# A change to a kernel

A Trainium2 kernel in Tile for eight cores. Each change is traced through the code before it is run; then its result is given, and at the end why.

## The inputs

From the reference program:

~~~python
D_MODEL = 1024
BATCH = 1
SEQ = 256
DEPTH = 2
GROUP_HEADS = 4
HEAD_DIM = 64
GROUP_WIDTH = GROUP_HEADS * HEAD_DIM
N_GROUPS = 4
D_MIX = N_GROUPS * GROUP_WIDTH
BLOCK = 128
RET_CHUNK = 128
MLA_Q_RANK = 256
MLA_KV_RANK = 128
MLA_NOPE = 64
MLA_ROPE = 32
MLA_V = 64
ROPE_BASE = 10000.0
FORGET_BIAS_INIT = 4.0
PEER_HEADS = 8
PEER_KEYS = 128
PEER_EXPERTS = PEER_KEYS * PEER_KEYS
PEER_HALF = 128
PEER_QDIM = 2 * PEER_HALF
PEER_TOPK = 16
PEER_CHUNK = 128
EPS = 1e-6
IN_SPLITS = (GROUP_WIDTH,) * 4 + (GROUP_WIDTH,) * 3 + (GROUP_HEADS,) + (GROUP_WIDTH,) * 3 + (MLA_Q_RANK, MLA_KV_RANK, MLA_ROPE)
D_IN = sum(IN_SPLITS)
kernel_name = 'hybrid_ret_fox_sb_mla_peer'
_drawn_inputs = setup_float32
def setup_float32(seed: int = 0) -> dict:
    key = jax.random.key(0)
    ks = jax.random.split(key, 16)
    f32 = jnp.float32
    def normal(k, shape, scale):
        return jax.random.normal(k, shape, f32) * scale
    def gain(k, shape):
        return 1.0 + 0.02 * jax.random.normal(k, shape, f32)
    return {
        'x': normal(ks[0], (BATCH, SEQ, D_MODEL), 1.0),
        'norm_mix': gain(ks[1], (DEPTH, D_MODEL)),
        'w_in': normal(ks[2], (DEPTH, D_MODEL, D_IN), D_MODEL ** -0.5),
        'b_forget': FORGET_BIAS_INIT + 0.5 * jax.random.normal(ks[3], (DEPTH, GROUP_HEADS), f32),
        'norm_cq': gain(ks[4], (DEPTH, MLA_Q_RANK)),
        'norm_ckv': gain(ks[5], (DEPTH, MLA_KV_RANK)),
        'w_uq': normal(ks[6], (DEPTH, MLA_Q_RANK, GROUP_HEADS * (MLA_NOPE + MLA_ROPE)), MLA_Q_RANK ** -0.5),
        'w_ukv': normal(ks[7], (DEPTH, MLA_KV_RANK, GROUP_HEADS * (MLA_NOPE + MLA_V)), MLA_KV_RANK ** -0.5),
        'head_gain': gain(ks[8], (DEPTH, D_MIX)),
        'w_out': normal(ks[9], (DEPTH, D_MIX, D_MODEL), D_MIX ** -0.5),
        'norm_ffn': gain(ks[10], (DEPTH, D_MODEL)),
        'w_query': normal(ks[11], (DEPTH, D_MODEL, PEER_HEADS * PEER_QDIM), D_MODEL ** -0.5),
        'sub_keys': normal(ks[12], (DEPTH, PEER_HEADS, 2, PEER_KEYS, PEER_HALF), PEER_HALF ** -0.5),
        'expert_u': normal(ks[13], (DEPTH, PEER_EXPERTS, D_MODEL), D_MODEL ** -0.5),
        'expert_v': normal(ks[14], (DEPTH, PEER_EXPERTS, D_MODEL), PEER_HEADS ** -0.5),
        'norm_final': gain(ks[15], (D_MODEL,)),
    }
def setup_float32(seed=0):
    import zlib
    import numpy as np
    out = dict(_drawn_inputs(seed))
    spreads = {}
    factors = {'norm_cq': 3.09, 'norm_final': 2.886}
    for name, (base, spread) in spreads.items():
        noise = np.random.default_rng([zlib.crc32(name.encode()), seed]).standard_normal(out[name].shape)
        drawn = base * np.exp(spread * noise) if base else spread * noise
        out[name] = __import__('jax').numpy.asarray(drawn.astype(out[name].dtype))
    for name, factor in factors.items():
        out[name] = (out[name] * factor).astype(out[name].dtype)
    return out
def setup_inputs():
    return {k: jnp.asarray(v).astype(jnp.bfloat16) for k, v in setup_float32(0).items()}
~~~

## The kernel

This version passes the check below. Parts that the changes do not touch are left out, as marked.

~~~python
import numpy as np
import ml_dtypes
import concourse.bass as bass
from concourse import mybir
from concourse.kernels.custom_comms.mesh import tile_mesh_allgather_device, tile_mesh_alltoall_device
BF = mybir.dt.bfloat16
F32 = mybir.dt.float32
F16 = mybir.dt.float16
I32 = mybir.dt.int32
ACT = mybir.ActivationFunctionType
OP = mybir.AluOpType
AX = mybir.AxisListType
RG = [list(range(8))]
# ... lines 14 to 16 left out
BIG = -1e30
NC_ = 54
RQ, RK, RV, RGT, FQ, FK, FV, FF, SQ, SK, SV, CQ, CKV, KR = (
# ... lines 20 to 58 left out
        st = np.where(rel > 0, 0.0, BIG).astype(f32).reshape(2, 128, 128).transpose(1, 0, 2).reshape(128, 256)
# ... lines 60 to 65 left out
    ident = np.eye(128, dtype=f32)
    kp = np.arange(128)
    uneg = np.where(kp[:, None] >= kp[None, :], -1.0, 0.0).astype(f32)
    kd = np.zeros((128, 256), f32)
    kd[64:128] = r32
    code = (63 - np.arange(NC_)).astype(f32)
# ... lines 72 to 85 left out
def kernel(tc, ins, outs):
    nc = tc.nc
    V, S, G, T, SY = nc.vector, nc.scalar, nc.gpsimd, nc.tensor, nc.sync
# ... lines 89 to 93 left out
    pid = nc.partition_id()
    hd = pid // 2
# ... lines 96 to 103 left out
        tc.manual_schedule(engines={E.PE, E.Activation, E.DVE, E.SP}),
    ):
        def ps(shape, dt=F32):
            return pp.tile(shape, dt, tag="ps", name="ps")
        def f1(name):
            return kp.tile([128, 256], F32, name=name, tag="f1", bufs=6)
# ... lines 110 to 112 left out
        vr = cp.tile([22, 128], BF, name="vr")
# ... lines 114 to 117 left out
        ident, fold_a, fold_d, iota = cb[:, 0:128], cb[:, 128:256], cb[:, 256:384], cb[:, 384:512]
        uneg_b = cb[:, 512:640]
        code1, code2 = cb[:, 640:640 + NC_], cb[:, 640 + NC_:640 + 2 * NC_]
        bfg = cp.tile([1, 2], BF, name="bfg")
        pf = cp.tile([128, 512], F32, name="pf")
        decay, ropeQ, ropeQD = pf[:, 0:256], pf[:, 256:384], pf[:, 384:512]
        cf = cp.tile([128, 512], F32, name="cf")
        ropeK, ropeKD = cf[:, 0:256], cf[:, 256:512]
# ... lines 126 to 146 stand in the diff
            t["kBC"] = wp.tile([128, 8, 128], BF, name="kBC")
            t["cD"] = wp.tile([128, 8, 416], BF, name="cD")
            t["v"] = wp.tile([128, 8, 256], BF, name="vw")
            t["qA"] = wp.tile([128, 8, 128], BF, name="qA")
            t["qBC"] = wp.tile([128, 8, 128], BF, name="qBC")
            t["misc"] = wp.tile([128, 8, 128], BF, name="miscw")
            t["ff"] = wp.tile([128, 8, 4], BF, name="ffw")
            t["uq"] = wp.tile([128, 2, 128], BF, name="uqw")
            t["ukv"] = wp.tile([128, 128], BF, name="ukvw")
            return t
        def win_loads(l, t):
            w = ins["w_in"][l].rearrange("(k p) c -> p k c", p=128)
            def col(dst, base):
                return lambda: slow(SY.dma_start(dst, w[:, :, bass.ds(hd * 64 + base, 64)]))
            def misc():
                SY.dma_start(t["ff"][:], w[:, :, FF:FF + 4])
            def up():
                SY.dma_start(t["uq"][:, :, 0:96], ins["w_uq"][l].rearrange("(c p) f -> p c f", p=128))
                SY.dma_start(t["ukv"][:], ins["w_ukv"][l])
            return [lambda: SY.dma_start(t["cD"][:, 0:4, :], w[:, 0:4, CQ:CQ + 416]),
# ... lines 167 to 174 stand in the diff
            eng.tensor_copy(t["misc"][:, :, 64:96], t["cD"][:, :, 384:416])
            eng.tensor_copy(t["misc"][:, :, 96:112], t["cD"][:, :, 400:416])
            eng.tensor_copy(t["misc"][:, :, 112:128], t["cD"][:, :, 384:400])
            eng.tensor_copy(t["misc"][:, :, 0:1], t["ff"][:, :, bass.ds(hd, 1)])
        def rot_up(t, eng):
            eng.tensor_copy(t["uq"][:, :, 96:112], t["uq"][:, :, 80:96])
            eng.tensor_copy(t["uq"][:, :, 112:128], t["uq"][:, :, 64:80])
        def rot_qk(t, eng):
            for n in ("kA", "qA"):
                eng.tensor_copy(t[n][:, :, 64:96], t[n][:, :, 32:64])
                eng.tensor_copy(t[n][:, :, 96:128], t[n][:, :, 0:32])
        def load_wout(l):
            wo = wp.tile([128, 2, 4, 128], BF, name="wo")
# ... lines 188 to 191 left out
        def load_wq(l):
            wq = wp.tile([128, 8, 256], BF, name="wq")
# ... lines 194 to 198 left out
        def make_keyT(ky):
# ... lines 200 to 202 left out
            keyT = wp.tile([128, 256], F32, name="keyT", bufs=2)
            V.tensor_copy(keyT[:], kt_ps[:])
            return keyT
        chain = {"n": 0, "last": []}
        def slow(d):
            n = chain["n"]
            if n and len(chain["last"]) >= n:
                tc.add_manual_dep(d.ins, chain["last"][-n], mybir.DependencyInfo(
# ... lines 211 to 213 left out
        class Experts:
# ... lines 215 to 218 left out
            def u_dma(self, n):
                for m in range(self.nd, min(16, self.nd + n)):
                    self.un[m] = sp.tile([128, 1024], BF, name="un")
                    slow(SY.dma_start(self.un[m][:], ins["expert_u"][self.l, m * 128:m * 128 + 128, :]))
                self.nd = min(16, self.nd + n)
            def u_tr(self, n, engines="AV"):
                for m in range(self.nt, min(16, self.nt + n)):
                    tp = ps([128, 1024], BF)
# ... lines 227 to 233 stand in the diff
                self.nt = min(16, self.nt + n)
            def step(self, n, engines="AV"):
                for _ in range(n):
                    self.u_tr(1, engines)
                    self.u_dma(1)
            def v_dma(self, n):
                if self.v is None:
                    self.v = wp.tile([128, 16, 1024], BF, name="vexp")
                for m in range(self.nv, min(16, self.nv + n)):
                    slow(SY.dma_start(self.v[:, m, :], ins["expert_v"][self.l, m * 128:m * 128 + 128, :]))
                self.nv = min(16, self.nv + n)
        w = alloc_win()
# ... lines 246 to 257 stand in the diff
        ones_f = cp.tile([128, 128], F32, name="ones_f")
        V.memset(ones_f[:], 1.0)
        neg1_f = cp.tile([128, 128], F32, name="neg1_f")
        V.memset(neg1_f[:], -1.0)
        epst = cp.tile([128, 1], F32, name="epst")
        V.memset(epst[:], EPS)
        bfs = cp.tile([1, 2], F32, name="bfs")
        zcol = cp.tile([128, 4], F32, name="zcol")
# ... lines 266 to 268 left out
        ident_f = cp.tile([128, 128], F32, name="ident_f")
        V.tensor_copy(ident_f[:], ident)
        uneg = cp.tile([128, 128], F32, name="uneg")
        V.tensor_copy(uneg[:], uneg_b)
        iota_i = cp.tile([128, 128, 8], F16, name="iota_i")
        ix = cp.tile([128, 256], I32, name="ix")
        vec = cp.tile([128, 22], F32, name="vec")
        def rsq(out, ss, n, bias):
            S.activation(out, ss, ACT.Ln, bias=bias, scale=1.0 / n)
# ... lines 278 to 298 stand in the diff
            rsq(r[:], ss[:], 1024, epst[:])
            xq = kp.tile([128, 8, 128], F16, name="xq", tag="b2", bufs=4)
            V.tensor_copy(xq[:], X[:, :, bass.ds(own * 128, 128)])
            def projT(wt, rhs, n):
                p = ps([128, n])
                for k in range(8):
                    T.matmul(p[:], wt[:, k, :], rhs[:, k, :], start=(k == 0), stop=(k == 7))
                return p
# ... lines 307 to 319 left out
            ckv = kp.tile([128, 256], F16, name="ckv")
            V.tensor_tensor(ckv[:], p_ckv[:], rrep[:], OP.mult)
            sq = kp.tile([128, 256], F16, name="sq_kv")
            V.tensor_tensor(sq[:], ckv[:], ckv[:], OP.mult)
            cq = kp.tile([128, 2, 128], F16, name="cq")
# ... lines 325 to 330 left out
            T.matmul(p_s[:], ones_b[:], sq[:], start=True, stop=True)
            rkv = f1("rkv")
            rsq(rkv[:], p_s[:], 128, epst[:])
            p_sq = ps([128, 128])
            for c in range(2):
                T.matmul(p_sq[:], ones_b[:], sqq[:, c, :], start=(c == 0), stop=(c == 1))
# ... lines 337 to 342 stand in the diff
            G.tensor_tensor(krs[64:128, :], rrep[64:128, :], ropeKD[64:128, :], OP.mult)
            ropeKr = f1("ropeKr")
            G.tensor_tensor(ropeKr[:], ropeK, rrep[:], OP.mult)
            ropeQr = kp.tile([128, 128], F32, name="ropeQr")
            G.tensor_tensor(ropeQr[:], ropeQ, rqrep, OP.mult)
            kBC = kp.tile([128, 256], F16, name="kBCa")
# ... lines 349 to 357 stand in the diff
                for k in range(8):
# ... lines 359 to 439 stand in the diff
                    T.transpose(tp[:, b, :], e[:, b * 128:b * 128 + 128], ident_h[:])
# ... lines 441 to 479 stand in the diff
            S.activation(y[:, 0, :], O_a[:], ACT.Copy, scale=st[:, 4:5])
            yp = ps([128, 2, 128], F16)
# ... lines 482 to 491 left out
            tile_mesh_allgather_device(tc, yall[:], ysnd[:], "R p f -> S p R f", replica_groups=RG)
            bg(2)
            p = ps([128, 2, 128])
            n = 0
            for c in range(2):
                for h in range(4):
# ... lines 498 to 507 stand in the diff
            for b in range(2):
# ... lines 509 to 526 stand in the diff
            for b in range(2):
                for hf in range(2):
                    T.matmul(sc[:, b, hf, :], qT[:, hf, b * 128:b * 128 + 128], keyT[:, hf * 128:hf * 128 + 128], start=True, stop=True)
            act = kp.tile([128, 16, 256], F16, name="act")
            def mm1(m):
                p = ps([128, 2, 256])
                for i in range(2):
                    for k in range(8):
                        T.matmul(p[:, i, :], uT[:, m + i, k, :], hn[:, k, :], start=(k == 0), stop=(k == 7))
                return p
            def gelu(m, p):
                S.activation(act[:, m:m + 2, :], p[:], ACT.Gelu)
# ... lines 539 to 541 left out
            tidx = kp.tile([128, 2, 2, 16], I32, name="tidx")
            tif = kp.tile([128, 2, 2, 16], F32, name="tif")
            cs = kp.tile([128, 2, NC_], F32, name="cs")
# ... lines 545 to 547 left out
            gx = kp.tile([128, 2, NC_], F32, name="gx")
# ... lines 549 to 556 left out
            def rects(eng, dst, src, b):
                o = 0
                for (a0, a1, nb) in RECTS:
                    na = a1 - a0
                    eng.tensor_tensor(
                        dst[:, b, o:o + na * nb].rearrange("p (a c) -> p a c", a=na),
# ... lines 563 to 585 stand in the diff
            def third_level(b):
                tau = best[:, b, 15:16]
                V.scalar_tensor_tensor(kk[:, b, 0, :], cs[:, b, :], tau, ke[:, b, :], OP.is_ge, OP.mult)
                V.scalar_tensor_tensor(gx[:, b, :], gx[:, b, :], 0.5, code1, OP.mult, OP.add)
                V.scalar_tensor_tensor(kk[:, b, 1, :], cs[:, b, :], tau, gx[:, b, :], OP.is_ge, OP.mult)
# ... lines 591 to 607 left out
            gr = [None, None]
            def select(b):
                p = ps([128, 3, 16])
                lv = lall[b][:].rearrange("p h (k c) -> p (h k) c", c=3)
                for q in range(3):
                    T.matmul(p[:, q, :], lv[:, :, q], sel, start=True, stop=True)
# ... lines 614 to 638 stand in the diff
                    a = act[:, m:m + 4, b * 128:b * 128 + 128].rearrange("p i (r t) -> p i r t", r=8)
                    V.tensor_tensor(a, a, gv[:, m:m + 4], OP.mult)
            orc = [None, None]
            osum = [None, None]
            def mm2(b, between=None):
                osn = kp.tile([128, 1024], F16, name="osn", tag="b2", bufs=4)
                po = [ps([128, 512]) for _ in range(2)]
                for hf in range(2):
# ... lines 647 to 650 left out
                    else:
                        S.activation(osn[:, 512:768], po[1][:, 0:256], ACT.Copy)
                        if between is not None:
                            between()
                        V.tensor_copy(osn[:, 768:1024], po[1][:, 256:512])
                orc[b] = kp.tile([128, 8, 128], F16, name="orc", tag="b2", bufs=4)
                tile_mesh_alltoall_device(tc, orc[b][:], osn[:].rearrange("p (s d) -> p s d", s=8), replica_groups=RG)
            def reduce_x(b):
                p = ps([128, 128])
# ... lines 660 to 693 stand in the diff
        ss0 = kp.tile([128, 2], F32, name="ss0")
        junk = kp.tile([128, 1024], BF, name="junk", tag="b2", bufs=4)
        for b in range(2):
            S.activation(junk[:], x_nat[:, b, :], ACT.Square, accum_out=ss0[:, b:b + 1])
        tps = []
        for k2_ in range(0, 8, 4):
            tp = ps([128, 4, 256], BF)
            tps.append(tp)
        for b in range(2):
            for k in range(8):
                T.transpose(tps[k // 4][:, k % 4, b * 128:b * 128 + 128], x_nat[:, b, k * 128:k * 128 + 128], ident)
        vrp = ps([128, 8], BF)
        T.transpose(vrp[:], vr[0:8, :], ident[0:8, 0:8])
        V.tensor_copy(vec[:, 0:8], vrp[:])
# ... lines 708 to 727 stand in the diff
                    T.transpose(tp[:, b * 128:b * 128 + 128], x_own[:, b, :], ident)
                V.tensor_copy(xres[:], tp[:])
# ... lines 730 to 744 stand in the diff
                nxt["w"] = alloc_win()
                for f in win_loads(1, nxt["w"]):
                    f()
                nxt["wo"] = load_wout(1)
                nxt["wq"], nxt["ky"] = load_wq(1)
                nxt["ex"] = Experts(1)
                nxt["ex"].u_dma(5)
            elif n == 3:
                rot_misc(nxt["w"], V)
                rot_up(nxt["w"], V)
# ... lines 755 to 799 stand in the diff
~~~

## The check

Each version is built for the chip and then run in the instruction-level simulator with its race detector on. The run must end, and the outputs must be finite and agree with the reference within bounds. A version can fail by a data race, a semaphore race, a deadlock, NaN or inf, wrong values, a read of memory that it has not written, or a refusal by the build. The simulator fills memory that was never written with NaN and refuses most reads of bytes that still belong to an earlier tile. Tile gives a tile its slot at its first write; tiles of one tag take their slots in the order in which the code first writes them, while other ready work may be reordered; a deadlock over slots is found when the kernel is built.

## Change 1, to the kernel above

~~~diff
--- before.py
+++ after.py
@@ -126,21 +126,23 @@
         pb = cp.tile([128, 528], BF, name="pb")
         maskb, strictT, sel = pb[:, 0:256], pb[:, 256:512], pb[:, 512:528]
         x_own = cp.tile([128, 2, 128], BF, name="x_own")
-        def load_rows():
-            SY.dma_start(vr[12:16, :], ins["norm_cq"].rearrange("l (c p) -> (l c) p", p=128))
-            SY.dma_start(vr[16:18, :], ins["norm_ckv"][:, :])
-            SY.dma_start(bfg[:], ins["b_forget"].rearrange("l a -> a l"))
-            SY.dma_start(vr[8:9, :], ins["norm_mix"][1:2, bass.ds(pid * 128, 128)])
-            SY.dma_start(vr[9:11, :], ins["norm_ffn"][:, :])
-            SY.dma_start(vr[11:12, :], ins["norm_final"].rearrange("(a p) -> a p", a=1))
-            for l in range(2):
-                for c in range(2):
-                    SY.dma_start(vr[18 + 2 * l + c:19 + 2 * l + c, :].rearrange("a (e d) -> a e d", e=2),
-                                 ins["head_gain"][l:l + 1, :].rearrange("a (e f) -> a e f", e=4)[:, 2 * c:2 * c + 2, bass.ds(hd * 64, 64)])
+        rows = [lambda: SY.dma_start(vr[12:16, :], ins["norm_cq"].rearrange("l (c p) -> (l c) p", p=128)),
+                lambda: SY.dma_start(vr[16:18, :], ins["norm_ckv"][:, :]),
+                lambda: SY.dma_start(bfg[:], ins["b_forget"].rearrange("l a -> a l")),
+                lambda: SY.dma_start(vr[8:9, :], ins["norm_mix"][1:2, bass.ds(pid * 128, 128)]),
+                lambda: SY.dma_start(vr[9:11, :], ins["norm_ffn"][:, :]),
+                lambda: SY.dma_start(vr[11:12, :], ins["norm_final"].rearrange("(a p) -> a p", a=1))]
+        def gain_row(l, c):
+            return lambda: SY.dma_start(vr[18 + 2 * l + c:19 + 2 * l + c, :].rearrange("a (e d) -> a e d", e=2),
+                                        ins["head_gain"][l:l + 1, :].rearrange("a (e f) -> a e f", e=4)[:, 2 * c:2 * c + 2, bass.ds(hd * 64, 64)])
+        rows += [gain_row(l, c) for l in range(2) for c in range(2)]
         def load_tables():
             SY.dma_start(cf[:], d_cf[:, :])
+            rows.pop(0)()
             SY.dma_start(pf[:], d_pf[bass.ds(pid, 1), :, :].rearrange("a p f -> (a p) f"))
+            rows.pop(0)()
             SY.dma_start(pb[:], d_pb[bass.ds(pid, 1), :, :].rearrange("a p f -> (a p) f"))
+            rows.pop(0)()
         def alloc_win():
             t = {}
             t["kA"] = wp.tile([128, 8, 128], BF, name="kA")
@@ -167,8 +169,8 @@
                     lambda: SY.dma_start(t["cD"][:, 4:8, :], w[:, 4:8, CQ:CQ + 416]), misc,
                     col(t["kBC"][:, :, 0:64], FK), col(t["kBC"][:, :, 64:128], SK),
                     col(t["qBC"][:, :, 0:64], FQ), col(t["qBC"][:, :, 64:128], SQ),
-                    col(t["v"][:, :, 0:64], RV), col(t["v"][:, :, 64:128], FV), col(t["v"][:, :, 128:192], SV), up,
-                    col(t["kA"][:, :, 0:64], RK), col(t["qA"][:, :, 0:64], RQ),
+                    col(t["kA"][:, :, 0:64], RK), col(t["qA"][:, :, 0:64], RQ), up,
+                    col(t["v"][:, :, 0:64], RV), col(t["v"][:, :, 64:128], FV), col(t["v"][:, :, 128:192], SV),
                     col(t["v"][:, :, 192:256], RGT)]
         def rot_misc(t, eng):
             eng.memset(t["misc"][:, :, 0:64], 0.0)
@@ -227,7 +229,9 @@
                     for k in range(8):
                         T.transpose(tp[:, k * 128:k * 128 + 128], self.un[m][:, k * 128:k * 128 + 128], ident)
                     dst = self.uT[:, m].rearrange("p k e -> p (k e)")
-                    if engines[m % len(engines)] == "V":
+                    if engines[m % len(engines)] == "P":
+                        G.tensor_copy(dst, tp[:])
+                    elif engines[m % len(engines)] == "V":
                         V.tensor_copy(dst, tp[:])
                     else:
                         S.activation(dst, tp[:], ACT.Copy)
@@ -246,12 +250,15 @@
         lw = win_loads(0, w)
         for f in lw[0:3]:
             f()
-        load_rows()
         for f in lw[3:7]:
             f()
+            if rows:
+                rows.pop(0)()
         load_tables()
         for f in lw[7:]:
             f()
+            if rows:
+                rows.pop(0)()
         SY.dma_start(x_own[:], xsrc[:, :, bass.ds(pid * 128, 128)])
         ones_b = cp.tile([128, 128], BF, name="ones_b")
         V.memset(ones_b[:], 1.0)
@@ -278,21 +285,24 @@
             S.activation(out, out, ACT.Exp, scale=-0.5)
         def ln_exp_tables():
             S.preload_act_table_set("natural_log_exp_and_others")
-        def send_x(xres, gcol):
-            snd = kp.tile([128, 260], F16, name="snd", bufs=2)
-            rcv = kp.tile([128, 8, 260], F16, name="rcv", tag="rcv", bufs=2)
+        def send_x(xres, gcol, between=None):
+            snd = kp.tile([128, 256], F16, name="snd", bufs=2)
+            rcv = kp.tile([128, 8, 256], F16, name="rcv", tag="rcv", bufs=2)
             sq = f1("sqx")
+            V.tensor_scalar(snd[:], xres[:], vec[:, gcol:gcol + 1], None, OP.mult)
             S.activation(sq[:], xres[:], ACT.Square)
-            V.tensor_scalar(snd[:, 0:256], xres[:], vec[:, gcol:gcol + 1], None, OP.mult)
+            tile_mesh_allgather_device(tc, rcv[:], snd[:], "R p f -> S p R f", replica_groups=RG)
             p = ps([128, 2])
             for b in range(2):
                 T.matmul(p[:, b:b + 1], sq[:, b * 128:b * 128 + 128], ones_f[:, 0:1], start=True, stop=True)
-            V.tensor_copy(snd[:, 256:260].bitcast(F32), p[:])
-            tile_mesh_allgather_device(tc, rcv[:].bitcast(I32), snd[:].bitcast(I32), "R p f -> S p R f", replica_groups=RG)
-            return rcv
-        def sumsq(rcv):
+            s2 = kp.tile([128, 2], F32, name="s2", bufs=2)
+            r2 = kp.tile([128, 8, 2], F32, name="r2", bufs=2)
+            V.tensor_copy(s2[:], p[:])
+            tile_mesh_allgather_device(tc, r2[:].bitcast(I32), s2[:].bitcast(I32), "R p f -> S p R f", replica_groups=RG)
+            return rcv, r2
+        def sumsq(r2):
             ss = kp.tile([128, 2], F32, name="ssx", bufs=2)
-            V.tensor_reduce(ss[:], rcv[:, :, 256:260].bitcast(F32).rearrange("p r b -> p b r"), AX.X, OP.add)
+            V.tensor_reduce(ss[:], r2[:].rearrange("p r b -> p b r"), AX.X, OP.add)
             return ss
         def phase_a(l, X, ss, w, wo, xres, bg):
             r = kp.tile([128, 2], F32, name="rA")
@@ -337,6 +347,7 @@
             rcq = kp.tile([128, 128], F32, name="rcq")
             rsq(rcq[:], p_sq[:], 256, epst[:])
             p_qbc = projT(w["qBC"], xq, 128)
+            bg(3)
             ff = kp.tile([1, 3, 256], F32, name="ffrow", tag="ffrow")
             V.tensor_tensor(ff[:, 0, :], p_misc[0:1, :], rrep[0:1, :], OP.mult)
             krs = f1("krs")
@@ -349,9 +360,33 @@
             V.tensor_tensor(kBC[:], p_kbc[:], rrep[:], OP.mult)
             qBC = kp.tile([128, 128], F16, name="qBCa")
             V.scalar_tensor_tensor(qBC[:], p_qbc[:], 0.125, rqrep, OP.mult, OP.mult)
+            p_ka = projT(w["kA"], X, 256)
+            zc = ps([128, 2, 128])
+            T.matmul(zc[:].rearrange("p a b -> p (a b)"), ident, strictT, start=True, stop=False, skip_group_check=True)
+            for b in range(2):
+                T.matmul(zc[:, b, :], kBC[64:128, b * 128:b * 128 + 128], qBC[64:128, :], start=False, stop=False, skip_group_check=True)
+            zf = zc[:].rearrange("p a b -> p (a b)")
+            p_qa = projT(w["qA"], xq, 128)
             S.activation(ff[:, 1, :], ff[:, 0, :], ACT.Abs, bias=bfs[:, l:l + 1])
+            ab = f1("c_ab")
+            S.activation(ab[:], zf, ACT.Abs)
             S.activation(ff[:, 1, :], ff[:, 1, :], ACT.Exp, scale=-1.0)
+            S.activation(ab[:], ab[:], ACT.Exp, scale=-1.0)
+            S.activation(ab[:], ab[:], ACT.Ln, bias=1.0)
             S.activation(ff[:, 1, :], ff[:, 1, :], ACT.Ln, bias=1.0)
+            kD = kp.tile([128, 256], F16, name="kD")
+            ckvn = kp.tile([128, 256], F16, name="ckvn")
+            cqn = kp.tile([128, 2, 128], F16, name="cqn")
+            for c in range(2):
+                V.scalar_tensor_tensor(cqn[:, c, :], cq[:, c, :], vec[:, 12 + 2 * l + c:13 + 2 * l + c], rcq[:], OP.mult, OP.mult)
+            V.scalar_tensor_tensor(ckvn[:], ckv[:], vec[:, 16 + l:17 + l], rkv[:], OP.mult, OP.mult)
+            p_uq = ps([128, 128])
+            for c in range(2):
+                T.matmul(p_uq[:], w["uq"][:, c, :], cqn[:, c, :], start=(c == 0), stop=(c == 1))
+            p_kn = ps([64, 256])
+            T.matmul(p_kn[:], w["ukv"][:, 0:64], ckvn[:], start=True, stop=True)
+            qAp = kp.tile([128, 128], F16, name="qAp")
+            V.tensor_tensor(qAp[:], p_qa[:], ropeQr[:], OP.mult)
             vv = kp.tile([128, 2, 192], F16, name="vv")
             def value(b):
                 p = ps([128, 192])
@@ -359,81 +394,59 @@
                     T.matmul(p[:], X[:, k, b * 128:b * 128 + 128], w["v"][:, k, 0:192], start=(k == 0), stop=(k == 7))
                 return p
             pv = [value(0)]
-            zc = ps([128, 2, 128])
-            T.matmul(zc[:].rearrange("p a b -> p (a b)"), ident, strictT, start=True, stop=False, skip_group_check=True)
-            for b in range(2):
-                T.matmul(zc[:, b, :], kBC[64:128, b * 128:b * 128 + 128], qBC[64:128, :], start=False, stop=False, skip_group_check=True)
-            zf = zc[:].rearrange("p a b -> p (a b)")
-            pv.append(value(1))
-            ab = f1("c_ab")
-            S.activation(ab[:], zf, ACT.Abs)
-            S.activation(ab[:], ab[:], ACT.Exp, scale=-1.0)
-            S.activation(ab[:], ab[:], ACT.Ln, bias=1.0)
-            kD = kp.tile([128, 256], F16, name="kD")
-            ckvn = kp.tile([128, 256], F16, name="ckvn")
-            V.scalar_tensor_tensor(ckvn[:], ckv[:], vec[:, 16 + l:17 + l], rkv[:], OP.mult, OP.mult)
-            cqn = kp.tile([128, 2, 128], F16, name="cqn")
-            for c in range(2):
-                V.scalar_tensor_tensor(cqn[:, c, :], cq[:, c, :], vec[:, 12 + 2 * l + c:13 + 2 * l + c], rcq[:], OP.mult, OP.mult)
+            qDp = kp.tile([128, 128], F16, name="qDp")
+            V.scalar_tensor_tensor(qDp[:], p_uq[:], 96.0 ** -0.5, ropeQD, OP.mult, OP.mult)
+            spl = f1("c_sp")
+            V.scalar_tensor_tensor(spl[:], zf, 0.0, ab[:], OP.max, OP.add)
             V.tensor_scalar(ff[:, 2, :], ff[:, 0, :], bfs[:, l:l + 1], 0.0, OP.add, OP.min)
             V.tensor_tensor_scan(ff[:, 0, :], ff[:, 1, :], ff[:, 2, :], 0.0, OP.add, OP.subtract)
-            p_uq = ps([128, 128])
-            for c in range(2):
-                T.matmul(p_uq[:], w["uq"][:, c, :], cqn[:, c, :], start=(c == 0), stop=(c == 1))
-            p_kn = ps([64, 256])
-            T.matmul(p_kn[:], w["ukv"][:, 0:64], ckvn[:], start=True, stop=True)
-            spl = f1("c_sp")
-            V.scalar_tensor_tensor(spl[:], zf, 0.0, ab[:], OP.max, OP.add)
-            qDp = kp.tile([128, 128], F16, name="qDp")
-            V.scalar_tensor_tensor(qDp[:], p_uq[:], 96.0 ** -0.5, ropeQD, OP.mult, OP.mult)
+            S.activation(kD[0:64, :], p_kn[:], ACT.Copy)
             V.tensor_tensor(kD[64:128, :], p_misc[64:128, :], krs[64:128, :], OP.mult)
-            S.activation(kD[0:64, :], p_kn[:], ACT.Copy)
-            p_ka = projT(w["kA"], X, 256)
-            T.matmul(zc[:, 1, :], uneg[:], spl[:, 128:256], start=False, stop=False, skip_group_check=True)
-            T.matmul(zc[:, 0, :], neg1_f[:], spl[:, 128:256], start=False, stop=False, skip_group_check=True)
-            T.matmul(zc[:, 0, :], uneg[:], spl[:, 0:128], start=False, stop=True, skip_group_check=True)
             p_fd = ps([128, 128])
             T.matmul(p_fd[:], fold_d, qDp[:], start=True, stop=True)
             qD = kp.tile([128, 128], F16, name="qDa")
             S.activation(qD[:], p_fd[:], ACT.Copy)
+            p_fa = ps([128, 128])
+            T.matmul(p_fa[:], fold_a, qAp[:], start=True, stop=True)
+            qA = kp.tile([128, 128], F16, name="qAa")
+            S.activation(qA[:], p_fa[:], ACT.Copy)
+            kA = kp.tile([128, 256], F16, name="kAa")
+            V.tensor_tensor(kA[:], p_ka[:], ropeKr[:], OP.mult)
+            T.matmul(zc[:, 1, :], uneg[:], spl[:, 128:256], start=False, stop=False, skip_group_check=True)
+            T.matmul(zc[:, 0, :], neg1_f[:], spl[:, 128:256], start=False, stop=False, skip_group_check=True)
+            T.matmul(zc[:, 0, :], uneg[:], spl[:, 0:128], start=False, stop=True, skip_group_check=True)
+            sd = ps([128, 256])
+            T.matmul(sd[:], ident, maskb, start=True, stop=False)
+            T.matmul(sd[:], qD[:], kD[:], start=False, stop=True)
             sb = ps([128, 256])
             T.matmul(sb[:], ident, maskb, start=True, stop=False)
             T.matmul(sb[:], qBC[0:64, :], kBC[0:64, :], start=False, stop=False)
             T.matmul(sb[:], ones_f[0:1, :], ff[:, 0, :], start=False, stop=True)
-            for b in range(2):
-                S.activation(vv[:, b, :], pv[b][:], ACT.Copy, scale=r[:, b:b + 1])
-            p_qa = projT(w["qA"], xq, 128)
-            sd = ps([128, 256])
-            T.matmul(sd[:], ident, maskb, start=True, stop=False)
-            T.matmul(sd[:], qD[:], kD[:], start=False, stop=True)
             st = kp.tile([128, 20], F32, name="st")
             wc = kp.tile([128, 256], F16, name="c_w")
             S.activation(wc[:], zf, ACT.Exp)
+            V.tensor_reduce(st[:, 2:3], sd[:], AX.X, OP.max, negate=True)
             V.tensor_reduce(st[:, 1:2], sb[:], AX.X, OP.max, negate=True)
+            sa = ps([128, 2, 128])
+            for b in range(2):
+                T.matmul(sa[:, b, :], kA[:, b * 128:b * 128 + 128], qA[:], start=True, stop=True)
+            pv.append(value(1))
+            eD = kp.tile([128, 256], F16, name="sm_e", bufs=2)
+            S.activation(eD[:], sd[:], ACT.Exp, bias=st[:, 2:3], accum_out=zcol[:, 3:4])
             eB = kp.tile([128, 256], F16, name="sm_e", bufs=2)
             S.activation(eB[:], sb[:], ACT.Exp, bias=st[:, 1:2], accum_out=zcol[:, 1:2])
-            kA = kp.tile([128, 256], F16, name="kAa")
-            qAp = kp.tile([128, 128], F16, name="qAp")
-            V.tensor_tensor(qAp[:], p_qa[:], ropeQr[:], OP.mult)
-            V.tensor_reduce(st[:, 2:3], sd[:], AX.X, OP.max, negate=True)
-            eD = kp.tile([128, 256], F16, name="sm_e", bufs=2)
-            S.activation(eD[:], sd[:], ACT.Exp, bias=st[:, 2:3], accum_out=zcol[:, 3:4])
-            V.tensor_tensor(kA[:], p_ka[:], ropeKr[:], OP.mult)
-            p_fa = ps([128, 128])
-            T.matmul(p_fa[:], fold_a, qAp[:], start=True, stop=True)
+            wa = kp.tile([128, 256], F16, name="a_w")
+            V.tensor_tensor(wa[:], sa[:].rearrange("p a b -> p (a b)"), decay, OP.mult)
             p_g = ps([128, 64])
             for k in range(8):
                 T.matmul(p_g[:], xq[:, k, :], w["v"][:, k, 192:256], start=(k == 0), stop=(k == 7))
             p_vd = ps([128, 2, 64])
             for b in range(2):
                 T.matmul(p_vd[:, b, :], ckvn[:, b * 128:b * 128 + 128], w["ukv"][:, 64:128], start=True, stop=True)
-            qA = kp.tile([128, 128], F16, name="qAa")
-            S.activation(qA[:], p_fa[:], ACT.Copy)
+            S.activation(vv[:, 0, :], pv[0][:], ACT.Copy, scale=r[:, 0:1])
+            V.tensor_scalar(vv[:, 1, :], pv[1][:], r[:, 1:2], None, OP.mult)
             vD = kp.tile([128, 2, 64], F16, name="vD")
             S.activation(vD[:], p_vd[:], ACT.Copy)
-            O = ps([128, 4, 64])
-            for b in range(2):
-                T.matmul(O[:, 2, :], wc[:, b * 128:b * 128 + 128], vv[:, b, 128:192], start=(b == 0), stop=(b == 1))
             def tr_e(e):
                 tp = ps([128, 2, 128], F16)
                 for b in range(2):
@@ -441,39 +454,37 @@
                 eT = kp.tile([128, 2, 128], F16, name="sm_eT", bufs=2)
                 V.tensor_copy(eT[:], tp[:])
                 return eT
+            eDT = tr_e(eD)
+            O = ps([128, 4, 64])
+            for b in range(2):
+                T.matmul(O[:, 0, :], wa[:, b * 128:b * 128 + 128], vv[:, b, 0:64], start=(b == 0), stop=(b == 1))
             eBT = tr_e(eB)
             for b in range(2):
-                T.matmul(O[:, 1, :], eBT[:, b, :], vv[:, b, 64:128], start=(b == 0), stop=(b == 1))
-            eDT = tr_e(eD)
-            sa = ps([128, 2, 128])
-            for b in range(2):
-                T.matmul(sa[:, b, :], kA[:, b * 128:b * 128 + 128], qA[:], start=True, stop=True)
-            for b in range(2):
-                T.matmul(O[:, 3, :], eDT[:, b, :], vD[:, b, :], start=(b == 0), stop=(b == 1))
-            wa = kp.tile([128, 256], F16, name="a_w")
-            V.tensor_tensor(wa[:], sa[:].rearrange("p a b -> p (a b)"), decay, OP.mult)
+                T.matmul(O[:, 2, :], wc[:, b * 128:b * 128 + 128], vv[:, b, 128:192], start=(b == 0), stop=(b == 1))
             g = kp.tile([128, 4, 64], F32, name="gate", tag="f1", bufs=6)
             V.tensor_scalar(g[:, 0, :], p_g[:], rq[:], None, OP.mult)
             V.tensor_scalar(g[:, 1, :], g[:, 0, :], -80.0, None, OP.max)
+            S.activation(g[:, 2, :], g[:, 1, :], ACT.Exp, scale=-1.0)
             osq = f1("osq")
-            S.activation(osq[:, 128:192], O[:, 2, :], ACT.Square, accum_out=st[:, 10:11])
-            S.activation(g[:, 2, :], g[:, 1, :], ACT.Exp, scale=-1.0)
-            for b in range(2):
-                T.matmul(O[:, 0, :], wa[:, b * 128:b * 128 + 128], vv[:, b, 0:64], start=(b == 0), stop=(b == 1))
-            bg(1)
-            V.tensor_scalar(g[:, 2, :], g[:, 2, :], 1.0, None, OP.add)
             O_a = kp.tile([128, 64], F32, name="O_a")
             V.tensor_reduce(st[:, 3:4], O[:, 0, :], AX.X, OP.add)
-            S.activation(osq[:, 64:128], O[:, 1, :], ACT.Square, accum_out=st[:, 9:10])
-            S.activation(osq[:, 192:256], O[:, 3, :], ACT.Square, accum_out=st[:, 11:12])
-            V.reciprocal(g[:, 3, :], g[:, 2, :])
+            for b in range(2):
+                T.matmul(O[:, 3, :], eDT[:, b, :], vD[:, b, :], start=(b == 0), stop=(b == 1))
+            for b in range(2):
+                T.matmul(O[:, 1, :], eBT[:, b, :], vv[:, b, 64:128], start=(b == 0), stop=(b == 1))
+            S.activation(osq[:, 128:192], O[:, 2, :], ACT.Square, accum_out=st[:, 10:11])
             V.tensor_scalar(st[:, 3:4], st[:, 3:4], 1.0 / 64, None, OP.mult)
             V.scalar_tensor_tensor(st[:, 12:16], zcol[:], 64 * EPS, zcol[:], OP.mult, OP.mult)
             V.tensor_scalar(O_a[:], O[:, 0, :], st[:, 3:4], None, OP.subtract)
+            bg(1)
             S.activation(osq[:, 0:64], O_a[:], ACT.Square, accum_out=st[:, 8:9])
+            S.activation(osq[:, 192:256], O[:, 3, :], ACT.Square, accum_out=st[:, 11:12])
+            S.activation(osq[:, 64:128], O[:, 1, :], ACT.Square, accum_out=st[:, 9:10])
+            V.tensor_scalar(g[:, 2, :], g[:, 2, :], 1.0, None, OP.add)
+            V.reciprocal(g[:, 3, :], g[:, 2, :])
+            V.tensor_tensor(st[:, 8:12], st[:, 8:12], st[:, 12:16], OP.add)
             V.tensor_tensor(g[:, 3, :], g[:, 3, :], g[:, 0, :], OP.mult)
             V.tensor_tensor(O_a[:], O_a[:], g[:, 3, :], OP.mult)
-            V.tensor_tensor(st[:, 8:12], st[:, 8:12], st[:, 12:16], OP.add)
             rsq(st[:, 4:8], st[:, 8:12], 64, 0.0)
             y = kp.tile([128, 4, 64], F16, name="y")
             V.tensor_tensor(y[:, 1:4, :], O[:, 1:4, :], st[:, 5:8].unsqueeze(2).to_broadcast([128, 3, 64]), OP.mult)
@@ -498,10 +509,9 @@
                     T.matmul(p[:], wo[:, c, h, :], yall[:, 2 * h:2 * h + 2, c * 128:c * 128 + 128], start=(n == 0), stop=(n == 7))
                     n += 1
             V.tensor_tensor(xres[:], p[:].rearrange("p a b -> p (a b)"), xres[:], OP.add)
-        def phase_c(l, rcv, wq, keyT, ex, xres, bg):
-            X = rcv[:, :, 0:256]
+        def phase_c(l, X, r2, wq, keyT, ex, xres, bg):
             uT = ex.uT
-            ss = sumsq(rcv)
+            ss = sumsq(r2)
             r = kp.tile([128, 2], F32, name="rC")
             rsq(r[:], ss[:], 1024, epst[:])
             dg = kp.tile([128, 2, 128], F32, name="diag", bufs=2)
@@ -509,18 +519,17 @@
                 V.tensor_scalar(dg[:, b, :], ident_f[:], r[:, b:b + 1], None, OP.mult)
             bg(0)
             qT = kp.tile([128, 2, 256], F32, name="qT", tag="b2", bufs=4)
-            p_q = []
-            for hf in range(2):
+            def query(hf):
                 p = ps([128, 256])
                 for k in range(8):
                     T.matmul(p[:], wq[:, k, hf * 128:hf * 128 + 128], X[:, k, :], start=(k == 0), stop=(k == 7))
-                p_q.append(p)
-            S.activation(qT[:, 0, :], p_q[0][:], ACT.Copy)
+                S.activation(qT[:, hf, :], p[:], ACT.Copy)
+            query(0)
             p_rep = ps([128, 256])
             T.matmul(p_rep[:], ones_f[:], dg[:].rearrange("p a b -> p (a b)"), start=True, stop=True)
-            S.activation(qT[:, 1, :], p_q[1][:], ACT.Copy)
             rrep = kp.tile([128, 256], F16, name="rrb")
             S.activation(rrep[:], p_rep[:], ACT.Copy)
+            query(1)
             hn = kp.tile([128, 8, 256], F16, name="hn", tag="b4", bufs=3)
             V.tensor_tensor(hn[:], X[:], rrep[:].unsqueeze(1).to_broadcast([128, 8, 256]), OP.mult)
             sc = ps([128, 2, 2, 128])
@@ -563,23 +572,25 @@
                         src[:, b, 0, a0:a1].unsqueeze(2).to_broadcast([128, na, nb]),
                         src[:, b, 1, 0:nb].unsqueeze(1).to_broadcast([128, na, nb]), OP.add)
                     o += na * nb
-            def first_level(b):
+            def first_a(b):
                 V.scalar_tensor_tensor(s_i[:, b].rearrange("p b c -> p (b c)").bitcast(I32),
                                        sc[:, b].rearrange("p b c -> p (b c)").bitcast(I32), -128, ix[:], OP.bitwise_and, OP.bitwise_or)
                 for hf in range(2):
                     V.max(top[:, b, hf, 0:8], s_i[:, b, hf, :])
+            def first_b(b):
                 for hf in range(2):
                     V.match_replace(s_r[:, b, hf, :], top[:, b, hf, 0:8], s_i[:, b, hf, :], -3e38)
                 for hf in range(2):
                     V.max(top[:, b, hf, 8:16], s_r[:, b, hf, :])
                 V.tensor_scalar(tidx[:, b], top[:, b].bitcast(I32), 127, None, OP.bitwise_and)
                 rects(V, cs, top, b)
-                G.tensor_copy(tif[:, b], tidx[:, b])
-                G.tensor_scalar(tif[:, b, 0, :], tif[:, b, 0, :], 128.0, None, OP.mult)
+                V.tensor_scalar(gx[:, b, :], cs[:, b, :], cs[:, b, 0:1], None, OP.subtract)
+                S.activation(gx[:, b, :], gx[:, b, :], ACT.Exp, scale=r[:, b:b + 1])
+                G.tensor_scalar(tif[:, b, 0, :], tidx[:, b, 0, :], 128.0, None, OP.mult)
+                G.tensor_copy(tif[:, b, 1, :], tidx[:, b, 1, :])
                 rects(G, ke, tif, b)
                 G.tensor_tensor(ke[:, b, :], ke[:, b, :], code2, OP.add)
             def second_level(b):
-                V.tensor_scalar(gx[:, b, :], cs[:, b, :], cs[:, b, 0:1], None, OP.subtract)
                 V.max(best[:, b, 0:8], cs[:, b, :])
                 V.match_replace(c2[:, b, :], best[:, b, 0:8], cs[:, b, :], -3e38)
                 V.max(best[:, b, 8:16], c2[:, b, :])
@@ -614,25 +625,28 @@
                 sl = kp.tile([128, 3, 16], F16, name="sl", bufs=2)
                 V.tensor_copy(sl[:], p[:])
                 return sl
-            def build_g(b, sl):
-                gs = kp.tile([128, 8, 16, 16], F16, name="gs", tag="b4", bufs=3)
-                for t0 in (0, 8):
-                    J = kp.tile([128, 128, 8], F16, name="J", bufs=2)
-                    A0 = kp.tile([128, 128, 8], F16, name="A0", bufs=1)
-                    A = kp.tile([128, 128, 8], F16, name="A", bufs=2)
-                    def bc(q):
-                        return sl[:, q, t0:t0 + 8].unsqueeze(1).to_broadcast([128, 128, 8])
-                    V.tensor_tensor(A0[:], iota_i[:], bc(1), OP.is_equal)
-                    V.tensor_tensor(J[:], iota_i[:], bc(0), OP.is_equal)
-                    V.tensor_tensor(A[:], A0[:], bc(2), OP.mult)
-                    for t1 in (0, 4):
-                        p = ps([128, 4, 128])
-                        for t in range(4):
-                            T.matmul(p[:, t, :], J[:, :, t1 + t], A[:, :, t1 + t], start=True, stop=True)
-                        S.activation(gs[:, :, :, t0 + t1:t0 + t1 + 4].rearrange("p s i t -> p (s i) t"),
-                                     p[:].rearrange("p t i -> p i t"), ACT.Copy)
-                gr[b] = kp.tile([128, 8, 256], F16, name="gr", bufs=2)
-                tile_mesh_alltoall_device(tc, gr[b][:], gs[:].rearrange("p s i t -> p s (i t)"), replica_groups=RG)
+            gsv = [None, None]
+            def build_g(b, sl, t0):
+                if t0 == 0:
+                    gsv[b] = kp.tile([128, 8, 16, 16], F16, name="gs", tag="b4", bufs=3)
+                gs = gsv[b]
+                J = kp.tile([128, 128, 8], F16, name="J", bufs=2)
+                A0 = kp.tile([128, 128, 8], F16, name="A0", bufs=1)
+                A = kp.tile([128, 128, 8], F16, name="A", bufs=2)
+                def bc(q):
+                    return sl[:, q, t0:t0 + 8].unsqueeze(1).to_broadcast([128, 128, 8])
+                V.tensor_tensor(A0[:], iota_i[:], bc(1), OP.is_equal)
+                V.tensor_tensor(J[:], iota_i[:], bc(0), OP.is_equal)
+                V.tensor_tensor(A[:], A0[:], bc(2), OP.mult)
+                for t1 in (0, 4):
+                    p = ps([128, 4, 128])
+                    for t in range(4):
+                        T.matmul(p[:, t, :], J[:, :, t1 + t], A[:, :, t1 + t], start=True, stop=True)
+                    S.activation(gs[:, :, :, t0 + t1:t0 + t1 + 4].rearrange("p s i t -> p (s i) t"),
+                                 p[:].rearrange("p t i -> p i t"), ACT.Copy)
+                if t0 == 8:
+                    gr[b] = kp.tile([128, 8, 256], F16, name="gr", bufs=2)
+                    tile_mesh_alltoall_device(tc, gr[b][:], gs[:].rearrange("p s i t -> p s (i t)"), replica_groups=RG)
             def weigh(b):
                 gv = gr[b][:].rearrange("p r (i t) -> p i r t", i=16)
                 for m in range(0, 16, 4):
@@ -660,34 +674,42 @@
                 for k in range(8):
                     T.matmul(p[:], orc[b][:, k, :], ident_h[:], start=(k == 0), stop=(k == 7))
                 V.tensor_tensor(xres[:, b * 128:b * 128 + 128], p[:], xres[:, b * 128:b * 128 + 128], OP.add)
-            p1 = [mm1(m) for m in (0, 2, 4)]
-            first_level(0)
+            p1 = {m: mm1(m) for m in (0, 2, 4)}
+            first_a(0)
+            first_b(0)
             second_level(0)
-            S.activation(gx[:, 0, :], gx[:, 0, :], ACT.Exp, scale=r[:, 0:1])
-            first_level(1)
+            first_a(1)
             third_level(0)
+            first_b(1)
+            p1[6] = mm1(6)
+            for m in (0, 2, 4, 6):
+                gelu(m, p1[m])
+            bg(1)
+            s0 = select(0)
+            p1[8] = mm1(8)
+            gelu(8, p1[8])
+            build_g(0, s0, 0)
+            p1[10] = mm1(10)
+            gelu(10, p1[10])
+            build_g(0, s0, 8)
             second_level(1)
-            S.activation(gx[:, 1, :], gx[:, 1, :], ACT.Exp, scale=r[:, 1:2])
-            for p, m in zip(p1, (0, 2, 4)):
-                gelu(m, p)
-            bg(1)
-            for m in (6, 8, 10):
-                gelu(m, mm1(m))
             third_level(1)
-            s0 = select(0)
             gelu(12, mm1(12))
-            build_g(0, s0)
-            s1 = select(1)
             gelu(14, mm1(14))
             ln_exp_tables()
-            build_g(1, s1)
+            s1 = select(1)
+            weigh(0)
+            build_g(1, s1, 0)
+            build_g(1, s1, 8)
             bg(2)
-            weigh(0)
             mm2(0, lambda: weigh(1))
             bg(3)
             mm2(1)
             reduce_x(0)
-            bg(4)
+            if l == 0:
+                bg(4)
+            else:
+                finish(0)
             reduce_x(1)
         ln_exp_tables()
         X0 = kp.tile([128, 8, 256], F16, name="X0", tag="b4", bufs=3)
@@ -708,20 +730,21 @@
         for k in range(8):
             V.tensor_scalar(X0[:, k, :], tps[k // 4][:, k % 4, :], vec[:, k:k + 1], None, OP.mult)
         rot_misc(w, G)
-        vrp = ps([128, 22], BF)
-        T.transpose(vrp[:], vr[:], ident[0:22, 0:22])
-        V.tensor_copy(vec[:, 8:22], vrp[:, 8:22])
-        V.tensor_copy(bfs[:], bfg[:])
+        rot_qk(w, G)
         rot_up(w, G)
-        rot_qk(w, G)
         ex = Experts(0)
         ex.u_dma(5)
         wo = load_wout(0)
         wq, ky = load_wq(0)
         xres = kp.tile([128, 256], F32, name="xres")
         def bg_a0(n):
-            if n == 1:
-                ex.step(4)
+            if n == 3:
+                vrp = ps([128, 22], BF)
+                T.transpose(vrp[:], vr[:], ident[0:22, 0:22])
+                V.tensor_copy(vec[:, 8:22], vrp[:, 8:22])
+                V.tensor_copy(bfs[:], bfg[:])
+            elif n == 1:
+                ex.step(4, "A")
             else:
                 tp = ps([128, 256], BF)
                 for b in range(2):
@@ -730,15 +753,41 @@
                 V.tensor_copy(ix[:, 0:128], iota)
                 V.tensor_copy(ix[:, 128:256], iota)
                 V.tensor_copy(iota_i[:], iota.unsqueeze(2).to_broadcast([128, 128, 8]))
-                ex.step(2, "A")
+                ex.step(3, "AV")
+        fo = kp.tile([128, 2, 8, 128], BF, name="fo", tag="b4", bufs=3)
+        def finish(b):
+            xg = kp.tile([128, 128], F32, name="xg", tag="f1", bufs=6)
+            xb = xres[:, b * 128:b * 128 + 128]
+            V.tensor_scalar(xg[:], xb, vec[:, 11:12], None, OP.mult)
+            sq = kp.tile([128, 128], F32, name="sqf", tag="f1", bufs=6)
+            S.activation(sq[:], xb, ACT.Square)
+            fs = kp.tile([128, 130], F16, name="fs", bufs=2)
+            fr = kp.tile([128, 8, 130], F16, name="fr", tag="b2", bufs=4)
+            tpf = ps([128, 128])
+            T.transpose(tpf[:], xg[:], ident_f[:])
+            p = ps([128, 2])
+            T.matmul(p[:, 0:1], sq[:], ones_f[:, 0:1], start=True, stop=True)
+            S.activation(fs[:, 0:128], tpf[:], ACT.Copy)
+            V.tensor_copy(fs[:, 128:130].bitcast(F32), p[:, 0:1])
+            tile_mesh_allgather_device(tc, fr[:].bitcast(I32), fs[:].bitcast(I32), "R p f -> S p R f", replica_groups=RG)
+            fin[b] = fr
+        def write_out(b):
+            fr = fin[b]
+            ss = kp.tile([128, 1], F32, name="ssf", bufs=2)
+            V.tensor_reduce(ss[:], fr[:, :, 128:130].bitcast(F32).rearrange("p r b -> p b r"), AX.X, OP.add)
+            r = kp.tile([128, 1], F32, name="rF", bufs=2)
+            rsq(r[:], ss[:], 1024, epst[:])
+            V.tensor_scalar(fo[:, b], fr[:, :, 0:128], r[:, 0:1], None, OP.mult)
+            SY.dma_start(outs[0][0, b * 128:b * 128 + 128, :], fo[:, b].rearrange("p k c -> p (k c)"))
+        fin = [None, None]
         phase_a(0, X0, ss0, w, wo, xres, bg_a0)
-        rcv = send_x(xres, 9)
+        rcv, r2 = send_x(xres, 9)
         keyT = make_keyT(ky)
-        ex.step(3)
+        ex.step(4)
         nxt = {}
         def bg_c0(n):
             if n == 0:
-                ex.step(7)
+                ex.step(5)
                 ex.v_dma(16)
             elif n == 1:
                 chain["n"] = 2
@@ -755,45 +804,29 @@
                 rot_qk(nxt["w"], V)
             elif n == 4:
                 nxt["ex"].step(2)
-        phase_c(0, rcv, wq, keyT, ex, xres, bg_c0)
+        phase_c(0, rcv, r2, wq, keyT, ex, xres, bg_c0)
         ex, w, wo, wq = nxt["ex"], nxt["w"], nxt["wo"], nxt["wq"]
-        rcv = send_x(xres, 8)
+        rcv, r2 = send_x(xres, 8)
         keyT = make_keyT(nxt["ky"])
+        ex.step(3)
+        ss = sumsq(r2)
+        def bg_a1(n):
+            if n == 3:
+                chain["n"] = 3
+                ex.v_dma(6)
+            elif n == 1:
+                ex.step(3, "A")
+                ex.v_dma(4)
+            else:
+                ex.step(3)
+        phase_a(1, rcv[:], ss, w, wo, xres, bg_a1)
+        rcv, r2 = send_x(xres, 10)
         ex.step(4)
-        ss = sumsq(rcv)
-        def bg_a1(n):
-            if n == 1:
-                ex.v_dma(10)
-                return
-            ex.step(5)
-            ex.v_dma(3)
-        phase_a(1, rcv[:, :, 0:256], ss, w, wo, xres, bg_a1)
-        rcv = send_x(xres, 10)
-        ex.step(5)
-        ex.v_dma(16)
-        phase_c(1, rcv, wq, keyT, ex, xres, lambda n: None)
-        xg = f1("xg")
-        V.tensor_scalar(xg[:], xres[:], vec[:, 11:12], None, OP.mult)
-        sq = f1("sqx")
-        S.activation(sq[:], xres[:], ACT.Square)
-        fs = kp.tile([128, 260], F16, name="fs")
-        fr = kp.tile([128, 8, 260], F16, name="fr", tag="rcv", bufs=2)
-        tpf = ps([128, 2, 128])
-        for b in range(2):
-            T.transpose(tpf[:, b, :], xg[:, b * 128:b * 128 + 128], ident_f[:])
-        p = ps([128, 2])
-        for b in range(2):
-            T.matmul(p[:, b:b + 1], sq[:, b * 128:b * 128 + 128], ones_f[:, 0:1], start=True, stop=True)
-        S.activation(fs[:, 0:256], tpf[:].rearrange("p a b -> p (a b)"), ACT.Copy)
-        V.tensor_copy(fs[:, 256:260].bitcast(F32), p[:])
-        tile_mesh_allgather_device(tc, fr[:].bitcast(I32), fs[:].bitcast(I32), "R p f -> S p R f", replica_groups=RG)
-        ss = sumsq(fr)
-        r = kp.tile([128, 2], F32, name="rF")
-        rsq(r[:], ss[:], 1024, epst[:])
-        fo = kp.tile([128, 2, 8, 128], BF, name="fo", tag="b4", bufs=3)
-        for b in range(2):
-            if b:
-                S.activation(fo[:, b], fr[:, :, b * 128:b * 128 + 128], ACT.Copy, scale=r[:, b:b + 1])
-            else:
-                V.tensor_scalar(fo[:, b], fr[:, :, b * 128:b * 128 + 128], r[:, b:b + 1], None, OP.mult)
-            SY.dma_start(outs[0][0, b * 128:b * 128 + 128, :], fo[:, b].rearrange("p k c -> p (k c)"))
+        def bg_c1(n):
+            if n == 0:
+                ex.step(1)
+                ex.v_dma(16)
+        phase_c(1, rcv, r2, wq, keyT, ex, xres, bg_c1)
+        finish(1)
+        write_out(0)
+        write_out(1)
~~~

### Trace

1. Hunks in order.
   - `rows` list replaces `load_rows`: the same writes to `vr` and `bfg`, interleaved with weight loads.
   - `win_loads`: kA, qA and up move ahead of v.
   - `u_tr`: a "P" branch, `G.tensor_copy(dst, tp[:])`.
   - `send_x`/`sumsq`: one gather becomes two; `rcv` is 256 wide, new `s2`, `r2`.
   - `phase_a`: `bg(3)` added; projections, scores and O groups reordered over tags "ps", "f1", "sm_e".
   - `phase_c`: takes `X, r2`; `query(hf)`; first level split; `build_g` in halves; `weigh(0)` earlier.
   - `bg_a0`: takes over the `vr` transpose; step counts change.
   - `finish`/`write_out`: the tail per 128 tokens; `fs`, `fr` (now tag "b2"), `fo`.
   - Layer 1: new `bg_a1`, `bg_c1`.

2. Is every row of `vr` loaded? `rows` holds 6 + 4 = 10 loads. `lw[3:7]` pops 4, `load_tables` pops 3 without a guard (6 remain, so legal). `lw` has 14 entries (two cD, misc, two kBC, two qBC, kA, qA, up, three v, one RGT), so `lw[7:]` has 7 trips and pops the last 3. Rows 8 to 21 are covered; rows 0 to 7 were never in this list. `gain_row(l, c)` binds its arguments per call, so no late binding.

3. The "P" branch would have GpSimd read PSUM, which the Trainium skill's PSUM page forbids. Who passes "P"? The calls shown use the default "AV", "A" or "AV"; none has a P. The branch never emits an instruction.

4. `vec[:, 8:22]` and `bfs` are now written in `bg_a0(3)`. The call `bg(3)` stands after `p_qbc = projT(...)`. First printed readers are `S.activation(ff[:, 1, :], ..., bias=bfs[:, l:l + 1])` and `cqn` with `vec[:, 12 + 2 * l + c...]`, both later. Lines 307 to 319 and 325 to 330 are left out. The printed `sq` squares `ckv` before its vec gain, and the vec gains of `ckv` and `cq` are applied only in `ckvn`/`cqn`. In layer 1 the columns are already there.

5. `send_x`: `snd` is written in full, 256 columns, before its gather. `s2` is written from `p` in full before the second gather; `r2` has 8×2 fp32. `sumsq` reads `r2` as [128, 2, 8] and reduces to [128, 2]. F16 without a bitcast is also what `ysnd`, `gs` and `osn` send. Two gathers are now issued with no reader between them; the printed code already does the same with the two all-to-alls from `mm2(0)` and `mm2(1)`. The library's semaphores are not printed, so nothing further can be settled there.

6. PSUM slots in `phase_a`. PE, ACT, DVE and SP are in `manual_schedule`; the pool's count is unprinted, though PSUM has 8 banks. After `kBC` and `qBC` evacuate: p_misc, p_ka, zc, p_qa, p_uq, p_kn, pv0 is 7 live at most. The next new tile is p_fd. Before it, `qAp` frees p_qa, `qDp` frees p_uq, and the two `kD` writes free p_kn and p_misc; none of them needs p_fd. `kA` frees p_ka. Then zc, pv0, sd, sb, sa, pv1 are live; `wc` frees zc, `eD` and `eB` free sd and sb, `wa` frees sa, all before or independent of p_g and p_vd. Then the transposes and O. No release that a new tile needs waits on that tile.

7. Can the in-order engines form a cycle? DVE: `cqn`, `ckvn`, `qAp`, `qDp`, `spl`, scan, `kD`, `kA`, the maxima, `wa`, `vv[:, 1]`, the eDT copy. ACT: Abs/Exp/Ln, `kD[0:64]`, qD, qA, wc, eD, eB, `vv[:, 0]`, vD. Each input comes from an earlier line, including `spl` after `ab` and `qA` after p_fa. Program order is itself a valid order, so none.

8. Accumulation. A start clears the whole bank's bits on its quadrants, as the Trainium skill's PSUM page says. O's groups run 0, 2, 3, 1, each b=0 then b=1 with no other O start between. The `eB` transposes go to another tile. `sa` has only one-matmul groups. `zc` starts once with `ident, strictT`, and later matmuls use `start=False`. The Abs read of zc and the `spl` read both precede the uneg matmuls through `spl`. Sound.

9. `st[:, 8:12]`: column 10 from O[2], 8 from `O_a`, 11 from O[3], 9 from O[1], all before the addition of `st[:, 12:16]`. `zcol` columns 1 and 3 come from eB and eD, earlier. `O_a` is squared on ACT before DVE rescales it. The f1 ring's printed first writes (rkv, krs, ropeKr, c_ab, c_sp, gate, osq) keep their order; rkv is read last by `ckvn`, so osq finds a slot.

10. `phase_c`: live PSUM is sc plus p1[0], p1[2], p1[4], then p1[6] is fifth; `first_a(1)` has finished with sc. `gx` is formed in `first_b` after `rects(V, cs, top, b)` and read in `third_level` after it: `first_b(0)`, `second_level(0)`, `third_level(0)` run in that order, as do the three for b=1. `G.tensor_scalar(tif[:, b, 0, :], tidx..., 128.0)` and the copy cover both halves of `tif` from SBUF. Lines 591 to 607 are left out. gelu covers m = 0 to 14 before `weigh(0)`.

11. `build_g`: four half calls in order (0,0), (0,8), (1,0), (1,8). J and A rings of 2: the third waits for matmuls of the first, already issued. A0 has 1 slot, freed by `A` on DVE itself. `gs` of b is kept in `gsv[b]`, and t0 = 0 and 8 with t1 = 0, 4 write all 16 t positions before the all-to-all. Could `weigh(0)` at the head of DVE starve a peer? It waits for every core's exchange 0, whose producers precede it on each core, and for the gelu writes of `act`, which precede it too.

12. Expert counts. Layer 0: nd = 5; step 4 gives nt 4, nd 9; step 3 gives 7, 12; step 4 gives 11, 16; step 5 gives nt 16. Layer 1: nd = 5; steps 2, 3, 3, 3, 4, 1 sum to 16, the last in `bg_c1(0)`, before `mm1`. nd minus nt never exceeds the earlier 5. Loads of v: 6, 4, then the remainder to 16 before `mm2`. `vexp` is first rewritten in `bg_a1(3)`, after layer 0's mm2 in program order.

13. `finish` is reached from `phase_c` as a closure, and both it and `fin` are bound before the first call. `fs` is 260 bytes; the fp32 sits at byte 256, aligned, and 130 halves make 65 words. `tpf` gives [token, d], `p[:, 0:1]` sums squares per token. `write_out` reduces [128, 1, 8] to [128, 1] and scales [128, 8, 128]. `finish(0)` runs after `reduce_x(0)` completed columns 0 to 127, and `finish(1)` after `reduce_x(1)`.

14. Tag "b2", 4 slots, printed order qT, osn0, orc0, osn1, orc1, fr0, fr1. fr0 takes osn0's slot after its exchange, fr1 orc0's after `reduce_x(0)`; neither slot's release depends on fr0 or fr1. Tag "b4", 3 slots: hn, gs0, gs1, and `fo`, first written only in `write_out(0)`, when hn is dead. Its early `tile()` call takes no slot. Space grows by a few small tiles while two `rcv` shrink, so no sum is needed.

15. Weighing. No certain fault was found. The riskiest new access is the second gather into `r2` behind the first one; data order is closed by `V.tensor_copy(s2[:], p[:])` before it and by `sumsq(r2)` reading only `r2`, while the library's semaphores stay unseen. The late write of `vec` is closed by `bg(3)` preceding `cqn`. The forecast is a pass, with the residue on the unseen collective code.

Verdict before the run: it passes the check (chance of passing: 80 in 100).

### Result

The version passed the check.

## Why change 1 passed

A near version read memory that it had not written, or went out of bounds:

~~~text
concourse.bass_interp.WorkerFailure: Worker process crashed during simulation: 1 (exit code 1), 2 (exit code 1), 3 (exit code 1), 4 (exit code 1), 5 (exit code 1), 6 (exit code 1), 7 (exit code 1), 8 (exit code 1)
Worker 1 raised RuntimeError: Attempt to read data for sbuf tensor uT_235 (id: 39) accessed memory that's uninitialized
(The other workers' errors are in this exception's `raised`, and on stderr.)
~~~

From that version to this one:

~~~diff
--- before.py
+++ after.py
@@ -788,5 +788,5 @@
         def bg_c0(n):
             if n == 0:
-                ex.step(4)
+                ex.step(5)
                 ex.v_dma(16)
             elif n == 1:
~~~

The place most easily broken is the count of expert blocks transposed into `uT` before the matmuls that read it. `mm1(m)` reads `uT[:, m + i, k, :]` for all 16 blocks, and only `u_tr`, called by `ex.step`, is shown writing them. In layer 0 the steps are 4 in `bg_a0(1)`, 3 in `bg_a0(2)`, 4 after `send_x(xres, 9)`, and `ex.step(5)` in `bg_c0(0)`: 4 + 3 + 4 + 5 = 16. `bg(0)` stands before `p1 = {m: mm1(m) for m in (0, 2, 4)}`, so all blocks are written before the first read.

The near version had `ex.step(4)` there: 15 blocks, so block 15 was unwritten when `mm1(14)` read `uT[:, 15, k, :]`. That fits the message, "Attempt to read data for sbuf tensor uT_235 ... uninitialized"; it names no instruction, but the one line that differs leaves block 15 of layer 0, and no other block, without its write. Layer 1 sums to 2 + 3 + 3 + 3 + 4 + 1 = 16, also complete.

The deciding rule comes from the code's counts together with the message: the simulator refuses a matmul's read of memory never written.

On a chip. No chip run of this version is shown, and a pass in the simulator leaves that open.

The trace in hindsight. The forecast was right. Step 12 decided it: "step 5 gives nt 16" is the exact count the near version missed. Its layer 1 sum of 16 also recounts correctly. Step 15 named another place as riskiest, the second gather into `r2`, so the weakest margin was counted but not ranked.

Step 6 starts its count after `kBC` and `qBC` evacuate, so it leaves out layer 0's `vrp`, taken in `bg(3)` while p_misc, p_kbc and p_qbc still wait for evacuation; that moment holds 4 printed tiles, fewer than the step's 7, so its conclusion stands. Step 14's account of space is incomplete: `fr` takes 8 × 130 × 2 = 2080 bytes per partition against 2048 for the other printed "b2" tiles, so the four slots of that tag grow as well; the build accepted it.

Step 5's semaphores and step 6's pool size rested on unprinted lines; the pass settles the semaphores for the simulator only, while the pool size was settled when the kernel was built.

To carry over. When a change redistributes work over background calls with fixed counts, sum the counts per layer up to the first reader and compare the total with the blocks that reader covers.
